# A change to a kernel

A Trainium2 kernel in Tile. Each change is traced through the code before it is run; then its result is given, and at the end why.

## The inputs

From the reference program:

~~~python
D_MODEL = 1024
BATCH = 1
SEQ = 1024
DEPTH = 2
HEAD_DIM = 64
DSW_GROUPS = ((128, 1), (512, 4), (2048, 16))
DSW_HEADS_PER_GROUP = 4
DSW_HEADS = DSW_HEADS_PER_GROUP * len(DSW_GROUPS)
SB_HEADS = D_MODEL // (4 * HEAD_DIM)
W_A = DSW_HEADS * HEAD_DIM
W_B = SB_HEADS * HEAD_DIM
OUT_A = DSW_HEADS_PER_GROUP * HEAD_DIM
OUT_B = W_B
N_IN = 3 * W_A + 3 * W_B + 2 * D_MODEL
BLOCK = 128
D_FF = 2816
CONV_WIDTH = 3
RMS_EPS = 1e-6
kernel_name = "hybrid_dilated_stickbreaking_gated_block"
_drawn_inputs = setup_inputs
def setup_inputs(seed: int = 0) -> dict:
    key = jax.random.key(seed)
    ks = jax.random.split(key, 12)
    f32 = jnp.float32
    x = jax.random.normal(ks[0], (BATCH, SEQ, D_MODEL), f32)
    norm1 = 1.0 + 0.05 * jax.random.normal(ks[1], (DEPTH, D_MODEL), f32)
    w_in = jax.random.normal(ks[2], (DEPTH, D_MODEL, N_IN), f32) * D_MODEL ** -0.5
    b_gate = 0.01 * jax.random.normal(ks[3], (DEPTH, 2 * D_MODEL), f32)
    w_br = jax.random.normal(ks[4], (DEPTH, OUT_A + OUT_B, D_MODEL), f32) * OUT_A ** -0.5
    w_o = jax.random.normal(ks[5], (DEPTH, D_MODEL, D_MODEL), f32) * D_MODEL ** -0.5
    norm2 = 1.0 + 0.05 * jax.random.normal(ks[6], (DEPTH, D_MODEL), f32)
    w_up = jax.random.normal(ks[7], (DEPTH, D_MODEL, 2 * D_FF), f32) * D_MODEL ** -0.5
    conv_w = jax.random.normal(ks[8], (DEPTH, CONV_WIDTH, D_FF), f32) * CONV_WIDTH ** -0.5
    conv_b = 0.01 * jax.random.normal(ks[9], (DEPTH, D_FF), f32)
    w_down = jax.random.normal(ks[10], (DEPTH, D_FF, D_MODEL), f32) * D_FF ** -0.5
    norm_f = 1.0 + 0.05 * jax.random.normal(ks[11], (D_MODEL,), f32)
    return {"x": x, "norm1": norm1, "w_in": w_in, "b_gate": b_gate, "w_br": w_br, "w_o": w_o,
            "norm2": norm2, "w_up": w_up, "conv_w": conv_w, "conv_b": conv_b, "w_down": w_down,
            "norm_f": norm_f}
def setup_inputs(seed=0):
    import zlib
    import numpy as np
    out = dict(_drawn_inputs(seed))
    spreads = {}
    factors = {'b_gate': 25.687, 'conv_b': 7.577}
    for name, (base, spread) in spreads.items():
        noise = np.random.default_rng([zlib.crc32(name.encode()), seed]).standard_normal(out[name].shape)
        drawn = base * np.exp(spread * noise) if base else spread * noise
        out[name] = __import__('jax').numpy.asarray(drawn.astype(out[name].dtype))
    for name, factor in factors.items():
        out[name] = (out[name] * factor).astype(out[name].dtype)
    return out
~~~

## The kernel

This version passes the check below. Parts that the changes do not touch are left out, as marked.

~~~python
import concourse.bass as bass
import concourse.tile as tile
from concourse import mybir
from concourse._compat import with_exitstack
from concourse.masks import make_identity
F32 = mybir.dt.float32
F32R = mybir.dt.float32r
I32 = mybir.dt.int32
BF16 = mybir.dt.bfloat16
AF = mybir.ActivationFunctionType
ALU = mybir.AluOpType
PSUM = bass.MemoryType.PSUM
DRAM = bass.MemoryType.DRAM
P = 128
T = 1024
D = 1024
KD = D // P
HF = 512
DFF = 2816
NF = DFF // P
W_A = 768
OFF_QA, OFF_KA, OFF_VA = 0, W_A, 2 * W_A
OFF_QB, OFF_KB, OFF_VB = 2304, 2560, 2816
OFF_G = 3072
SCALE = 0.125
FAR = 1e30
SLOPES = [2.0 ** (-8.0 * h / 12) for h in range(1, 13)]
EPS = 1e-6
GRP = 2
NRAW = 2
PT = 5
WARM = 6
RATE = (0.7, 0.85, 1.0, 0.9)
AHEAD = 200
def f32(ap):
    return ap.bitcast(F32)
@with_exitstack
def trunk_kernel(ctx, tc, x, norm1, w_in, b_gate, w_br, w_o, norm2, w_up, conv_w, conv_b, w_down, norm_f, out, depth=None, probe=None):
# ... lines 39 to 42 left out
    cp = ctx.enter_context(tc.tile_pool(name="cp", bufs=1))
    sb = ctx.enter_context(tc.tile_pool(name="sb", bufs=1))
    ps = ctx.enter_context(tc.tile_pool(name="ps", bufs=2, space=PSUM))
    dr = ctx.enter_context(tc.tile_pool(name="dr", bufs=1, space=DRAM))
    ident = cp.tile([P, P], F32, name="ident")
    make_identity(nc, ident)
    ones = cp.tile([P, 1], F32, name="ones")
    pool.memset(ones, 1.0)
    eps = cp.tile([P, 1], F32, name="eps")
    pool.memset(eps, EPS)
    zero = cp.tile([P, 1], F32, name="zero")
    pool.memset(zero, 0.0)
    mask_b = cp.tile([P, P], BF16, name="mask_b")
    base0 = cp.tile([P, 256], BF16, name="base0")
    base2 = cp.tile([P, 256], BF16, name="base2")
    def masks():
        t = [sb.tile([P, 256], F32, tag="pt", bufs=PT, name=f"msk{i}") for i in range(3)]
# ... lines 60 to 66 left out
        rem = sb.tile([P, 256], I32, tag="pt", bufs=PT, name="rem")
# ... lines 68 to 72 left out
    g1 = cp.tile([P, 1, KD], F32, name="g1")
    g2 = cp.tile([P, 1, KD], F32, name="g2")
    bg = cp.tile([P, 1, 16], F32, name="bg")
    cw = cp.tile([P, 3, NF], F32, name="cw")
    cb = cp.tile([P, 1, NF], F32, name="cb")
    def columns(dst, src, raw):
        rows = src.shape[0] * (src.shape[1] // P)
        nc.sync.dma_start(raw[:rows, :], src.rearrange("a (c p) -> (a c) p", p=P))
        yield
        pt = ps.tile([P, 512], F32, tag="t", name="pt_c")
        pe.transpose(pt[:, :rows], raw[:rows, :], ident[:rows, :rows])
        dve.tensor_copy(dst.rearrange("p a c -> p (a c)"), pt[:, :rows])
    xs = [dr.tile([P, KD, HF], F32, name=f"xs{n}") for n in range(2)]
    gs = dr.tile([KD, 2, P, 2, HF], F32, name="gs")
    dn = [dr.tile([4, T], F32, name=f"dn{i}") for i in range(2)]
    df = [dr.tile([4, T], F32, name=f"df{i}") for i in range(2)]
    def bank(tag, name):
        return ps.tile([P, 512], F32, tag=tag, name=name)
    def small(name, dtype=F32):
        return sb.tile([P, 512], dtype, tag="pt", bufs=PT, name=name)
    def big(name, dtype=F32):
        return sb.tile([P, 2, T], dtype, tag="e8", bufs=6, name=name)
    def split(hi, lo, src):
        act.copy(hi, src)
        dve.tensor_tensor(lo, src, f32(hi), ALU.subtract)
    def weights(src, cols):
        per = 512 // cols
        got = []
        src = src.rearrange("(k p) n -> p k n", p=P)
        for r in range(0, KD, per):
            raw = sb.tile([P, per, cols], F32, tag="wr", bufs=NRAW, name="w_raw")
            nc.sync.dma_start(raw, src[:, r : r + per, :])
            hi = sb.tile([P, per, cols], F32R, tag="wh", bufs=4, name="w_hi")
            lo = sb.tile([P, per, cols], F32R, tag="wl", bufs=4, name="w_lo")
            split(hi, lo, raw)
            got += [(hi[:, i, :], lo[:, i, :]) for i in range(per)]
        return got
    def product(o, pairs, first=True, last=True):
        n = len(pairs)
        quantum = 2 * 512 // o.shape[-1]
        for i, ((lh, ll), (rh, rl)) in enumerate(pairs):
            pe.matmul(o, lh, rh, start=(first and i == 0), stop=False)
            pe.matmul(o, lh, rl, start=False, stop=False)
            pe.matmul(o, ll, rh, start=False, stop=(last and i == n - 1))
            if i % quantum == quantum - 1 and i < n - 1:
                yield
    def drive(side, main, ratio, lead=0):
        due = 0.0
        for _ in range(lead):
            next(main, 0)
        for _ in side:
            due += ratio
            while due >= 1.0:
                due -= 1.0
                if next(main, 0) == 0:
                    due = -1e9
        for _ in main:
            pass
    def relay(*units, primed=False):
        if not primed:
            next(units[0])
        for i, u in enumerate(units):
            if i + 1 < len(units):
                next(units[i + 1])
            yield from u
    class Dense:
        def __init__(self):
            self.main, self.fill, self.done = [], [], set()
            self.now = self.nxt = None
            self.due = 0.0
        def choose(self):
            if self.main and self.main[0][1] <= self.done:
                name, _, gen = self.main.pop(0)
            elif self.fill:
                name, gen = None, self.fill.pop(0)
            else:
                return None
            next(gen)
            return name, gen
        def step(self):
            while True:
                if self.now is None:
                    self.now = self.nxt or self.choose()
                    if self.now is None:
                        return False
                    self.nxt = self.choose()
                if next(self.now[1], 0) != 0:
                    return True
                self.done.add(self.now[0])
                self.now = None
        def advance(self, rate):
            self.due += rate
            while self.due >= 1.0:
                self.due -= 1.0
                if not self.step():
                    self.due = 0.0
        def until(self, names):
            while not set(names) <= self.done:
                assert self.step(), (names, self.done)
        def finish(self):
            while self.step():
                pass
    def attend(dense, items):
        late = None
        for i, (name, first, rest, rate, make) in enumerate(items):
# ... lines 178 to 194 left out
            def late(f=micro[-1][1], name=name):
                f()
                dense.done.add(name)
            nxt, nmicro = [], None
            pending = items[i + 1] if i + 1 < len(items) else None
            def begin():
                nonlocal pending, nxt, nmicro
                if pending and set(pending[1]) <= dense.done:
                    nxt, nmicro = pending[4]()
                    pending = None
# ... lines 205 to 230 left out
    H = [[None, None], [None, None]]
    def h_part(n, k):
        return H[n][0][:, k, :], H[n][1][:, k, :]
    def new_h(n):
        H[n] = [
            sb.tile([P, KD, HF], F32R, tag=f"hh{n}", name=f"hh{n}"),
            sb.tile([P, KD, HF], F32R, tag=f"hl{n}", name=f"hl{n}"),
        ]
    X = [None, None]
    def new_x(n):
        X[n] = sb.tile([P, KD, HF], F32, tag=f"x{n}", name=f"x{n}")
    ACC = [None, None]
    def norm_add(n, e):
        if e == 0:
            ACC[n] = sb.tile([P, 2, HF], F32, tag="ql", bufs=2, name="nrm")
        acc, sq = ACC[n][:, 0, :], ACC[n][:, 1, :]
        act.activation(sq if e else acc, X[n][:, e, :], AF.Square)
        if e:
            pool.tensor_tensor(acc, acc, sq, ALU.add)
    def norm(n, gain):
        acc = ACC[n][:, 0, :]
        ss = sb.tile([P, 8], F32, tag="ss", bufs=2, name="ss")
        yield
        tot = bank("t", "nrm_t")
        for c in range(4):
            pe.matmul(tot[:, c : c + 1], acc[:, c * P : (c + 1) * P], ones, start=True, stop=True, skip_group_check=True)
        yield
        act.activation(ss[:, 0:4], tot[:, 0:4], AF.Sqrt, bias=eps[:, 0:1], scale=1.0 / D)
        dve.reciprocal(ss[:, 4:8], ss[:, 0:4])
        yield
        rb = bank("t", "nrm_b")
        for c in range(4):
            pe.matmul(rb[:, c * P : (c + 1) * P], ss[:, 4 + c : 5 + c].to_broadcast([P, P]), ident, start=True, stop=True, skip_group_check=True)
        yield
        new_h(n)
        for e in range(KD):
            hf = small("hf")
            dve.scalar_tensor_tensor(hf, X[n][:, e, :], gain[:, e : e + 1], rb, ALU.mult, ALU.mult)
            hi, lo = H[n][0][:, e, :], H[n][1][:, e, :]
            act.copy(hi, hf)
            (pool if e % 2 else dve).tensor_tensor(lo, hf, f32(hi), ALU.subtract)
            if e < KD - 1:
                yield
    R = {}
    def values(key, l, off, tag, tiled):
        w = weights(w_in[l][:, off : off + 256], 256)
        yield
        vt = R[key] = sb.tile([P, 8, 4, P], F32R, tag=tag, name="v_" + tag)
# ... lines 279 to 296 left out
    def view(t, tiled, n):
        if tiled:
            return t.rearrange("p (r n j) -> p n r j", r=4, n=2)[:, n, :, :]
        return t[:, n * HF : (n + 1) * HF]
    def grid(o, tiled):
        return o.rearrange("p (j r) -> p r j", r=4) if tiled else o
    def keys_half(kt, w, n, tiled):
        o = bank("ps", "k_ps")
        yield from product(o, [(w[k], h_part(n, k)) for k in range(KD)])
        og = grid(o, tiled)
        ka, kb = view(kt[:, 0, :], tiled, n), view(kt[:, 1, :], tiled, n)
        act.copy(ka[0:64], og[0:64])
        act.copy(kb[64:128], og[64:128])
        dve.tensor_tensor(ka[64:128], og[0:64], f32(ka[0:64]), ALU.subtract)
        dve.tensor_tensor(kb[0:64], og[64:128], f32(kb[64:128]), ALU.subtract)
        yield
    def queries_half(q, w, n, tiled, scale):
        qt, ql = q
        o = bank("ps", "q_ps")
        yield from product(o, [(w[k], h_part(n, k)) for k in range(KD)])
        og = grid(o, tiled)
        qa, qb, qv = (view(a, tiled, n) for a in (qt[:, 0, :], qt[:, 1, :], ql))
        for q2, src in ((qa, og[0:64]), (qb, og[64:128])):
            act.mul(q2[0:64], src, scale)
            act.mul(q2[64:128], src, scale)
        dve.scalar_tensor_tensor(qv[0:64], og[0:64], scale, f32(qa[0:64]), ALU.mult, ALU.subtract)
        dve.scalar_tensor_tensor(qv[64:128], og[64:128], scale, f32(qb[64:128]), ALU.mult, ALU.subtract)
        yield
    def keys(key, l, off, tiled):
        w = weights(w_in[l][:, off : off + P], P)
        yield
        kt = R[key] = big("kt", F32R)
        for n in range(2):
            yield from keys_half(kt, w, n, tiled)
    def queries(key, l, off, tiled, scale):
        w = weights(w_in[l][:, off : off + P], P)
        yield
        q = R[key] = (big("qt", F32R), sb.tile([P, T], F32R, tag="ql", bufs=2, name="ql"))
        for n in range(2):
            yield from queries_half(q, w, n, tiled, scale)
    def keys_queries(kk, kq, l, offk, offq, scale):
        wk = weights(w_in[l][:, offk : offk + P], P)
        wq = weights(w_in[l][:, offq : offq + P], P)
        yield
        kt = R[kk] = big("kt", F32R)
        q = R[kq] = (big("qt", F32R), sb.tile([P, T], F32R, tag="ql", bufs=2, name="ql"))
        for n in range(2):
            yield from keys_half(kt, wk, n, False)
            yield from queries_half(q, wq, n, False, scale)
    def scores(o, s, q, k, qs, ks):
        qt, ql = q
        r = slice(64 * s, 64 * s + 64)
        pe.matmul(o, qt[:, s, qs], k[:, s, ks], start=True, stop=False, skip_group_check=True)
        pe.matmul(o, ql[r, qs], k[r, s, ks], start=False, stop=True, skip_group_check=True)
    def parts(src, n, name):
        hi, lo = small(name + "h", F32R), small(name + "l", F32R)
        with tc.high_priority(offset=AHEAD):
            split(hi[:, :n], lo[:, :n], src[:, :n])
        return hi, lo
    def fold(dst, o):
        n = o.shape[-1]
        tmp = small("fold")
        with tc.high_priority(offset=AHEAD):
            act.copy(tmp[0:64, :n], o[64:128, :])
            dve.tensor_tensor(dst, o[0:64, :], tmp[0:64, :n], ALU.add)
    def stick_item(pr, s, qp):
# ... lines 363 to 367 left out
        def score(a):
            i = 2 * qp + a
            L = P * (i + 1)
            bt = rows[a] = sb.tile([P, T], F32, tag="p4", bufs=4, name="beta")
# ... lines 372 to 385 left out
        def blocks(kb):
            return [(j, a) for j in range(2) for a in range(2) if kb + j <= 2 * qp + a]
        def turn(kb):
            tp = bank("t", "sb_t")
            todo = blocks(kb)
            for c, (j, a) in enumerate(todo):
                pe.transpose(tp[:, c * P : c * P + P], rows[a][:, (kb + j) * P : (kb + j + 1) * P], ident)
            shared[kb] = parts(tp, len(todo) * P, "sb")
# ... lines 394 to 413 left out
    def near_item(pr, s):
        if s == 0:
            R["st0", pr] = sb.tile([P, 2, 2, 8], F32, tag="st0", bufs=2, name="st0")
        if "on" not in R:
            R["on"] = big("on")
        q, k, vt, on, st = R["q0", pr], R["k0", pr], R["v0"], R["on"], R["st0", pr]
        slot = 2 * pr + s
        got, shared = {}, {}
        def score(m):
            if m == 0:
                shared["bias"] = sb.tile([P, 512], F32, tag="bias", name="bias0")
                dve.tensor_scalar(shared["bias"][:, 0:256], base0, SLOPES[slot], None, ALU.mult)
            if m % 2 == 0:
                got[m // 2] = sb.tile([P, T], F32, tag="p4", bufs=4, name="p0")
# ... lines 428 to 435 left out
            for b, c, zz in todo:
                pp = got[b // 4][:, 256 * (b % 4) + c : 256 * (b % 4) + 256]
                nm = st[:, 0, s, b : b + 1]
                dve.tensor_tensor_reduce(pp, zz, shared["bias"][:, c:256], 1.0, 3e38, ALU.add, ALU.min, nm)
                act.activation(pp, pp, AF.Exp, bias=nm, scale=-1.0, accum_out=st[:, 1, s, b : b + 1])
        def turn(i, some):
            tp = bank("t", "t0")
            w = 0
            for kb, bs in some:
                for b in bs:
                    col = 256 * (b % 4) + (P if b == kb else 0)
                    pe.transpose(tp[:, w * P : (w + 1) * P], got[b // 4][:, col : col + P], ident)
                    w += 1
            shared[i] = parts(tp, w * P, "p0")
        def apply(i, some, n, first, last):
# ... lines 451 to 466 left out
            if last:
                fold(on[64 * s : 64 * s + 64, pr, n * HF : (n + 1) * HF], o)
                if s == 1 and n == 1:
                    tp = bank("t", "st0_t")
                    pe.transpose(tp[0:32, 0:P], st.rearrange("p a s b -> p (a s b)"), ident)
                    row = sb.tile([32, P], F32, tag="pt", bufs=PT, name="st0_r")
# ... lines 473 to 489 left out
    def tok_view(d):
        return d.rearrange("c (n j r) -> j c n r", n=2, r=4)
    def far_item(pr, s, r, share):
        slot = 2 * pr + s
        qk = [(R["q1", pr], R["k1", pr]), (R["q2", pr], R["k2", pr])]
        if s == 0 and r == 0:
            R["st1", pr] = sb.tile([P, 2, 2, 2, 4], F32, tag="st1", bufs=2, name="st1")
            R["ot", pr] = None
        st = R["st1", pr]
        shared = {}
        def score():
            if r == 0:
                bias = share["bias"] = sb.tile([P, 2, 256], F32, tag="bias", name="bias1")
                dve.tensor_scalar(bias[:, 0, :], base0, 4.0 * SLOPES[4 + slot], None, ALU.mult)
                dve.tensor_scalar(bias[:, 1, :], base2, 4.0 * SLOPES[8 + slot], None, ALU.mult)
            bias = share["bias"]
            pt = shared["p"] = sb.tile([P, T], F32, tag="p4", bufs=4, name="p1")
            z0, z1 = bank("s", "z10"), bank("s", "z11")
            for g, (q, k) in enumerate(qk):
                scores(z0[:, P * g : P * g + P], s, q, k, slice(256 * r, 256 * r + P), slice(256 * r, 256 * r + P))
            for g, (q, k) in enumerate(qk):
                scores(z1[:, 256 * g : 256 * g + 256], s, q, k, slice(256 * r + P, 256 * r + 256), slice(256 * r, 256 * r + 256))
            for n in range(2):
                flat = pt[:, 256:768] if n else pt[:, 0:256]
                if n:
                    zz, pp, bb = z1, flat, bias.rearrange("p g c -> p (g c)")
                else:
                    zz, pp, bb = z0[:, 0:256].rearrange("p (g c) -> p g c", g=2), flat.rearrange("p (g c) -> p g c", g=2), bias[:, :, P:256]
                nm = st[:, 0, s, n, r : r + 1]
                dve.tensor_tensor_reduce(pp, zz, bb, 1.0, 3e38, ALU.add, ALU.min, nm)
                act.activation(flat, flat, AF.Exp, bias=nm, scale=-1.0, accum_out=st[:, 1, s, n, r : r + 1])
        def turn(g):
            pt = shared["p"]
            tp = bank("t", "t1")
            pe.transpose(tp[:, 0:P], pt[:, P * g : P * g + P], ident)
            pe.transpose(tp[:, P : 2 * P], pt[:, 256 + 256 * g : 384 + 256 * g], ident)
            pe.transpose(tp[:, 2 * P : 3 * P], pt[:, 384 + 256 * g : 512 + 256 * g], ident)
            shared[g] = parts(tp, 384, "p1")
        def apply(g):
            if r % 2 == 0 and g == 0:
                share["o"] = bank("o", "o1")
            o, oc, vt = share["o"], 256 * (r % 2), R["v1" if g == 0 else "v2"]
            for p in (0, 1):
                pe.matmul(o[:, oc : oc + 256], vt[:, r, slot, :], shared[g][p][:, 0:256], start=(r % 2 == 0 and g == 0 and p == 0), stop=False, skip_group_check=True)
            for p in (0, 1):
                pe.matmul(o[:, oc + P : oc + 256], vt[:, 4 + r, slot, :], shared[g][p][:, 256:384], start=False, stop=(r % 2 == 1 and g == 1 and p == 1), skip_group_check=True)
            if r % 2 == 1 and g == 1:
                if R["ot", pr] is None:
                    R["ot", pr] = sb.tile([P, T], F32, tag="ot", name="ot")
                fold(R["ot", pr][64 * s : 64 * s + 64, 512 * (r // 2) : 512 * (r // 2) + 512], o)
                if s == 1 and r == 3:
                    join(pr)
        return [score], [(lambda g=g: turn(g), lambda g=g: apply(g)) for g in range(2)]
    def join(pr):
        st, on, ot = R["st1", pr], R["on"], R["ot", pr]
        sn = sb.tile([P, 2, 2, 2, 4], F32, tag="sn", bufs=1, name="sn")
        nc.sync.dma_start(sn.rearrange("j a s n r -> j (a s) n r"), tok_view(dn[pr]))
        nat, far_ = (t.rearrange("j a s n r -> j a (s n r)") for t in (sn, st))
        w = sb.tile([P, 6, 16], F32, tag="sw", bufs=1, name="sw")
        f = sb.tile([P, 2, 16], F32, tag="sf", bufs=1, name="sf")
        dve.tensor_tensor(w[:, 0, :], nat[:, 0, :], far_[:, 0, :], ALU.min)
        dve.tensor_tensor(w[:, 1, :], w[:, 0, :], nat[:, 0, :], ALU.subtract)
        dve.tensor_tensor(w[:, 2, :], w[:, 0, :], far_[:, 0, :], ALU.subtract)
        act.activation(w[:, 1:3, :], w[:, 1:3, :], AF.Exp)
        dve.tensor_tensor(w[:, 3, :], w[:, 1, :], nat[:, 1, :], ALU.mult)
        dve.tensor_tensor(w[:, 4, :], w[:, 2, :], far_[:, 1, :], ALU.mult)
        dve.tensor_tensor(w[:, 3, :], w[:, 3, :], w[:, 4, :], ALU.add)
        dve.reciprocal(w[:, 5, :], w[:, 3, :])
        dve.tensor_tensor(f[:, 0, :], w[:, 1, :], w[:, 5, :], ALU.mult)
        dve.tensor_tensor(f[:, 1, :], w[:, 2, :], w[:, 5, :], ALU.mult)
        nc.sync.dma_start(tok_view(df[pr]), f.rearrange("j a (s n r) -> j (a s) n r", s=2, n=2))
        fn = sb.tile([P, T], F32, tag="p4", bufs=4, name="fn")
        ft = sb.tile([P, T], F32, tag="p4", bufs=4, name="ft")
        for a, t in enumerate((fn, ft)):
            for s in range(2):
                nc.sync.dma_start(t[64 * s : 64 * s + 64, :], df[pr][2 * a + s, :].partition_broadcast(64))
        dve.tensor_tensor(on[:, pr, :], on[:, pr, :], fn, ALU.mult)
        for n in range(2):
            src = ot.rearrange("p (r n j) -> p n j r", r=4, n=2)[:, n]
            fv = ft.rearrange("p (n j r) -> p n j r", n=2, r=4)[:, n]
            dve.tensor_tensor(fv, src, fv, ALU.mult)
        dve.tensor_tensor(on[:, pr, :], on[:, pr, :], ft, ALU.add)
    def gate(l, c):
        ab, e = c % 2, c // 2
        cc = ab * KD + e
        w = weights(w_in[l][:, OFF_G + cc * P : OFF_G + (cc + 1) * P], P)
        yield
        for n in range(2):
            o = bank("ps", "g_ps")
            yield from product(o, [(w[k], h_part(n, k)) for k in range(KD)])
            t = small("gt")
            act.activation(t, o, AF.Identity, bias=bg[:, 0, cc : cc + 1])
            nc.sync.dma_start(gs[e, n, :, ab, :], t)
            yield
    def wo_chunk(l, n, e):
        w = weights(w_o[l][:, e * P : (e + 1) * P], P)
        yield
        o = bank("ps", "o_ps")
        yield from product(o, [(w[k], h_part(n, k)) for k in range(KD)])
        dve.tensor_tensor(X[n][:, e, :], X[n][:, e, :], o, ALU.add)
        norm_add(n, e)
        yield
    def residual_in():
        for n in range(2):
            for c in range(4):
                xr = sb.tile([P, T], F32, tag="ot", name="xr")
                t0 = n * HF + c * P
                nc.sync.dma_start(xr, xin[t0 : t0 + P, :])
                for e0 in (0, 4):
                    yield
                    tp = bank("ps", "x_t")
                    for e in range(4):
                        pe.transpose(tp[:, e * P : (e + 1) * P], xr[:, (e0 + e) * P : (e0 + e + 1) * P], ident)
                    act.copy(X[n][:, e0 : e0 + 4, c * P : (c + 1) * P], tp.rearrange("p (e t) -> p e t", e=4))
    def mixer(l, pending):
        R.clear()
        if l == 0:
            masks()
        vectors = setup(l)
        next(vectors)
        if l == 0:
            head = relay(values("vb", l, OFF_VB, "x0", False), keys_queries(("kb", 0), ("qb", 0), l, OFF_KB, OFF_QB, SCALE))
        else:
            head = relay(keys_queries(("kb", 0), ("qb", 0), l, OFF_KB, OFF_QB, SCALE), values("vb", l, OFF_VB, "x0", False))
        drive(pending, head, 2.0 if l == 0 else 0.7, 0 if l == 0 else 2)
        for _ in vectors:
            pass
        dense = Dense()
        dense.fill = [gate(l, c) for c in range(16)]
        def kq(name, pr, after, off, tiled, scale):
            offk, offq = (OFF_KB, OFF_QB) if name == "b" else (OFF_KA, OFF_QA)
            return [
                (None, after, keys(("k" + name, pr), l, offk + off, tiled)),
                (name + str(pr), after, queries(("q" + name, pr), l, offq + off, tiled, scale)),
            ]
        dense.main = [
            *kq("b", 1, set(), P, False, SCALE),
            ("v0", set(), values("v0", l, OFF_VA, "x1", False)),
            *kq("0", 0, {"B07s"}, 0, False, -SCALE),
            *kq("0", 1, {"B17s"}, P, False, -SCALE),
            ("v1", {"B17"}, values("v1", l, OFF_VA + 256, "x0", True)),
            *kq("1", 0, {"N01s"}, 256, True, -SCALE),
            *kq("2", 0, {"N11s"}, 512, True, -SCALE),
            ("v2", {"N11"}, values("v2", l, OFF_VA + 512, "x1", True)),
            *kq("1", 1, {"T07s"}, 256 + P, True, -SCALE),
            *kq("2", 1, {"T07s"}, 512 + P, True, -SCALE),
        ]
        items = []
        for pr in range(2):
            for i in range(8):
                needs = ["b1"] if pr else []
                items.append((f"B{pr}{i}", needs, [], RATE[0], lambda pr=pr, i=i: stick_item(pr, i // 4, i % 4)))
        for pr in range(2):
            for s in range(2):
                items.append((f"N{pr}{s}", [f"0{pr}"], ["v0"], RATE[1], lambda pr=pr, s=s: near_item(pr, s)))
        for pr in range(2):
            share = {}
            for i in range(8):
                if i % 4 == 0:
                    share = {}
                items.append((f"T{pr}{i}", [f"1{pr}", f"2{pr}"], ["v1", "v2"], RATE[2 + pr], lambda pr=pr, i=i, share=share: far_item(pr, i // 4, i % 4, share)))
        attend(dense, items)
        dense.finish()
        on, ob = R["on"], R["ob"]
        for n in range(2):
            new_x(n)
            if l:
                nc.sync.dma_start(X[n], xs[n])
        oh = {}
        for nm, src in (("b", ob), ("a", on)):
            hi, lo = big("oh_" + nm, F32R), big("ol_" + nm, F32R)
            for n in range(2):
                for c in range(2):
                    sl = slice(n * HF, (n + 1) * HF)
                    split(hi[:, c, sl], lo[:, c, sl], src[:, c, sl])
            oh[nm] = (hi, lo)
        todo = [(n, e) for n in range(2) for e in range(KD)]
        gts, wbs, late = {}, [], []
        def gate_in(i):
            if i < len(todo):
                n, e = todo[i]
                gt = gts[i] = sb.tile([P, 2, HF], F32, tag="p4", bufs=4, name="gin")
                nc.sync.dma_start(gt, gs[e, n])
                act.activation(gt, gt, AF.Sigmoid)
        def branch_in(i):
            if i < len(todo):
                e, wb = todo[i][1], big("br_w", F32R)
                for q in range(2):
                    raw = sb.tile([P, 2, 256], F32, tag="wr", bufs=NRAW, name="br_raw")
                    nc.sync.dma_start(raw, w_br[l].rearrange("(k p) n -> p k n", p=P)[:, 2 * q : 2 * q + 2, e * P : (e + 2) * P])
                    split(*(wb[:, h, 512 * q : 512 * q + 512].rearrange("p (k n) -> p k n", k=2) for h in range(2)), raw)
                wbs.append([[wb[:, h, 512 * q : 512 * q + 512].rearrange("p (k n) -> p k n", k=2) for h in range(2)] for q in range(2)])
        def merged(n, e, m):
            split(H[n][0][:, e, :], H[n][1][:, e, :], m)
        residual = residual_in() if l == 0 else iter(())
        wo = [wo_chunk(l, n, e) for n in range(2) for e in range(KD)]
        next(wo[0])
        next(residual, None)
        branch_in(0)
        for i in range(3):
            gate_in(i)
        for i, (n, e) in enumerate(todo):
            sl = slice(n * HF, (n + 1) * HF)
            if e == 0:
                new_h(n)
            if e % 2 == 0:
                wb = wbs.pop(0)
                branch_in(i + 2)
            gt = gts.pop(i)
            ec = slice((e % 2) * P, (e % 2 + 1) * P)
            for ab, nm in enumerate("ab"):
                o = bank("st"[ab], "br_ps")
                (wh, wl), (xh, xl) = wb[ab], oh[nm]
                for _ in product(o, [((wh[:, c, ec], wl[:, c, ec]), (xh[:, c, sl], xl[:, c, sl])) for c in range(2)]):
                    pass
                dve.tensor_tensor(gt[:, ab, :], gt[:, ab, :], o, ALU.mult)
            m = small("mrg")
            pool.tensor_tensor(m, gt[:, 0, :], gt[:, 1, :], ALU.add)
            late.append((n, e, m))
            if len(late) > 1:
                merged(*late.pop(0))
            gate_in(i + 3)
            next(residual, None)
        merged(*late.pop(0))
        for _ in residual:
            pass
        drive(norm(0, g2[:, 0, :]), relay(*wo, primed=True), 2.5, 36)
        return norm(1, g2[:, 0, :])
    def ffn(l, pending, final):
        G, W = {}, {}
        def conv(j, n, o, halo):
            tap = [cw[:, i, j : j + 1] for i in range(3)]
            c = small("cv")
            act.activation(c, o, AF.Identity, bias=cb[:, 0, j : j + 1], scale=tap[2])
            dve.scalar_tensor_tensor(c[:, 1:], o[:, 0 : HF - 1], tap[1], c[:, 1:], ALU.mult, ALU.add)
            dve.scalar_tensor_tensor(c[:, 2:], o[:, 0 : HF - 2], tap[0], c[:, 2:], ALU.mult, ALU.add)
            if n == 0:
                dve.tensor_copy(halo, o[:, HF - 2 : HF])
            else:
                dve.scalar_tensor_tensor(c[:, 0:1], halo[:, 1:2], tap[1], c[:, 0:1], ALU.mult, ALU.add)
                dve.scalar_tensor_tensor(c[:, 0:2], halo, tap[0], c[:, 0:2], ALU.mult, ALU.add)
            act.activation(c, c, AF.Gelu)
            return c
        def begin(j):
            G[j] = big("gt", F32R)
            return sb.tile([P, 2], F32, tag="halo", bufs=2, name="halo")
        def part(j, vv, n, w, cs, halo):
            o = bank("s" if vv else "ps", "u_ps")
            yield from product(o, [(w[k], h_part(n, k)) for k in range(KD)])
            if vv == 0:
                cs[n] = conv(j, n, o, halo)
            else:
                sl = slice(n * HF, (n + 1) * HF)
                dve.tensor_tensor(cs[n], cs[n], o, ALU.mult)
                split(G[j][:, 0, sl], G[j][:, 1, sl], cs[n])
            yield
        def up_weights(j, vv):
            return weights(w_up[l][:, vv * DFF + j * P : vv * DFF + (j + 1) * P], P)
        def up_first():
            w = [up_weights(0, 0), up_weights(0, 1)]
            yield
            halo, cs = begin(0), {}
            for n in range(2):
                for vv in range(2):
                    yield from part(0, vv, n, w[vv], cs, halo)
        def up(j, vv, cs={}):
            w = up_weights(j, vv)
            yield
            if vv == 0:
                cs["halo"] = begin(j)
            for n in range(2):
                yield from part(j, vv, n, w, cs, cs["halo"])
        def wdown(j, i):
            if i < 2:
                hi = sb.tile([P, D], F32R, tag="p4", bufs=4, name="wd_hi")
                lo = sb.tile([P, D], F32R, tag="p4", bufs=4, name="wd_lo")
            else:
                both = big("wd", F32R)
                hi, lo = both[:, 0, :], both[:, 1, :]
            for c in (slice(0, 512), slice(512, 1024)):
                raw = sb.tile([P, 512], F32, tag="wr", bufs=NRAW, name="wd_raw")
                nc.sync.dma_start(raw, w_down[l][j * P : (j + 1) * P, c])
                split(hi[:, c], lo[:, c], raw)
            W[j] = (hi, lo)
        def down(js, n, e, sub=slice(0, HF)):
            ec = slice(e * P, (e + 1) * P)
            sl = slice(n * HF + sub.start, n * HF + sub.stop)
            o = bank("t" if e % 2 else "o", "d_ps")[:, : sub.stop - sub.start]
            for _ in product(o, [((W[j][0][:, ec], W[j][1][:, ec]), (G[j][:, 0, sl], G[j][:, 1, sl])) for j in js]):
                pass
            dve.tensor_tensor(X[n][:, e, sub], X[n][:, e, sub], o, ALU.add)
        sizes = [GRP] * ((NF - 4) // GRP) + [4]
        groups, at = [], 0
        for z in sizes:
            groups.append(list(range(at, at + z)))
            at += z
        def down_all(js):
            for i, j in enumerate(js):
                wdown(j, i)
            yield
            for n in range(2):
                for e in range(KD):
                    down(js, n, e)
                    yield
        units = [up_first()]
        for gi, js in enumerate(groups):
            for i, j in enumerate(js):
                if j:
                    units += [up(j, 0), up(j, 1)]
                if i == 0 and gi:
                    units.append(down_all(groups[gi - 1]))
        drive(pending, relay(*units), 0.7, 2)
        for i, j in enumerate(groups[-1]):
            wdown(j, i)
        return final(down, groups[-1])
    def enter(l):
        def go(down, js):
            for e in range(KD):
                down(js, 0, e)
                norm_add(0, e)
            nc.sync.dma_start(xs[0], X[0])
            def second():
                for e in range(KD):
                    down(js, 1, e)
                    norm_add(1, e)
                    yield
            drive(norm(0, g1[:, 0, :]), second(), 0.7, 2)
            nc.sync.dma_start(xs[1], X[1])
            return norm(1, g1[:, 0, :])
        return go
    def leave(down, js):
        gf = sb.tile([P, D], F32, tag="ot", name="gf")
        nc.sync.dma_start(gf, norm_f.partition_broadcast(P))
        def quarter(u):
            for e in range(KD):
                down(js, u // 2, e, slice(256 * (u % 2), 256 * (u % 2) + 256))
                yield
        def store(u):
            for c in range(2):
                n, t0 = u // 2, 256 * (u % 2) + c * P
                ss = sb.tile([P, 8], F32, tag="ss", bufs=2, name="ss")
                y = sb.tile([P, 2, HF], F32, tag="ql", bufs=2, name="y")
                tps = []
                for d2 in range(2):
                    tp = bank("s" if c else "ps", "y_t")
                    for d in range(4):
                        pe.transpose(tp[:, d * P : (d + 1) * P], X[n][:, 4 * d2 + d, t0 : t0 + P], ident)
                    act.activation(y[:, d2, :], tp, AF.Square, accum_out=ss[:, d2 : d2 + 1])
                    tps.append(tp)
                    yield
                dve.tensor_tensor(ss[:, 2:3], ss[:, 0:1], ss[:, 1:2], ALU.add)
                act.activation(ss[:, 3:4], ss[:, 2:3], AF.Sqrt, bias=eps[:, 0:1], scale=1.0 / D)
                dve.reciprocal(ss[:, 4:5], ss[:, 3:4])
                for d2 in range(2):
                    dve.scalar_tensor_tensor(y[:, d2, :], tps[d2], ss[:, 4:5], gf[:, d2 * HF : (d2 + 1) * HF], ALU.mult, ALU.mult)
                nc.sync.dma_start(yout[n * HF + t0 : n * HF + t0 + P, :], y.rearrange("p a b -> p (a b)"))
        for _ in quarter(0):
            pass
        for u in range(1, 4):
            g = quarter(u)
            next(g)
            next(g)
            drive(store(u - 1), g, 1.0)
        for _ in store(3):
            pass
    def first():
        gb = sb.tile([P, T], F32, tag="ot", name="gb")
        warm = sb.tile([P, 8], F32, tag="ss", bufs=2, name="warm")
        act.activation(warm[:, 0:1], eps, AF.Sqrt)
        wp = bank("t", "warm")
        for _ in range(WARM):
            pe.matmul(wp[:, 0:P], ident, ident, start=True, stop=True)
        for n in range(2):
            new_h(n)
            for c in range(4):
                t0 = n * HF + c * P
                xr = sb.tile([P, T], F32, tag="p4", bufs=4, name="xr")
                nc.sync.dma_start(xr, xin[t0 : t0 + P, :])
                if n == 0 and c == 0:
                    nc.sync.dma_start(gb, norm1[0].partition_broadcast(P))
                sq = sb.tile([P, T], F32, tag="ql", bufs=2, name="xsq")
                ss = sb.tile([P, 8], F32, tag="ss", bufs=2, name="ss")
                act.activation(sq, xr, AF.Square, accum_out=ss[:, 0:1])
                act.activation(ss[:, 1:2], ss[:, 0:1], AF.Sqrt, bias=eps[:, 0:1], scale=1.0 / D)
                dve.reciprocal(ss[:, 2:3], ss[:, 1:2])
                for e0 in (0, 4):
                    hd = slice(e0 * P, (e0 + 4) * P)
                    dve.scalar_tensor_tensor(xr[:, hd], xr[:, hd], ss[:, 2:3], gb[:, hd], ALU.mult, ALU.mult)
                    tp = bank("s", "x_t")
                    for e in range(4):
                        pe.transpose(tp[:, e * P : (e + 1) * P], xr[:, (e0 + e) * P : (e0 + e + 1) * P], ident)
                    tv = tp.rearrange("p (e t) -> p e t", e=4)
                    hi, lo = (h[:, e0 : e0 + 4, c * P : (c + 1) * P] for h in H[n])
                    split(hi, lo, tv)
                yield
    def setup(l):
        todo = [(g2, norm2[l : l + 1]), (bg, b_gate[l : l + 1]), (cw, conv_w[l]), (cb, conv_b[l : l + 1])]
        if l + 1 < depth:
            todo.append((g1, norm1[l + 1 : l + 2]))
        raw = big("raw_c").rearrange("p a (b c) -> p (a b) c", c=P)
        todo = [columns(d, s, raw[:, i, :]) for i, (d, s) in enumerate(todo)]
        for t in todo:
            next(t)
        yield
        for t in todo:
            for _ in t:
                pass
        yield
    with tc.manual_schedule(engines={mybir.EngineType.PE}):
        pending = first()
        next(pending)
        for l in range(depth):
            pending = mixer(l, pending)
            pending = ffn(l, pending, enter(l + 1) if l + 1 < depth else leave)
_INS = ["x", "norm1", "w_in", "b_gate", "w_br", "w_o", "norm2", "w_up", "conv_w", "conv_b", "w_down", "norm_f"]
def kernel(**inputs):
# ... lines 906 to 910 left out
    for name in _INS:
        a = np.ascontiguousarray(inputs[name])
        arrays[f"in_{name}_dram"] = a
        args.append(nc.dram_tensor(f"in_{name}_dram", a.shape, mybir.dt.from_np(a.dtype), kind="ExternalInput").ap())
    args.append(nc.dram_tensor("out_0_dram", (1, T, D), F32, kind="ExternalOutput").ap())
# ... lines 916 to 920 left out
~~~

## The check

Each version is built for the chip and then run in the instruction-level simulator with its race detector on. The run must end, and the outputs must be finite and agree with the reference within bounds. A version can fail by a data race, a semaphore race, a deadlock, NaN or inf, wrong values, a read of memory that it has not written, or a refusal by the build. The simulator fills memory that was never written with NaN and refuses most reads of bytes that still belong to an earlier tile. Tile gives a tile its slot at its first write; tiles of one tag take their slots in the order in which the code first writes them, while other ready work may be reordered; a deadlock over slots is found when the kernel is built.

## Change 1, to the kernel above

~~~diff
--- before.py
+++ after.py
@@ -592,7 +592,7 @@
     def residual_in():
         for n in range(2):
             for c in range(4):
-                xr = sb.tile([P, T], F32, tag="ot", name="xr")
+                xr = sb.tile([P, T], F32, tag="ql", bufs=2, name="xr")
                 t0 = n * HF + c * P
                 nc.sync.dma_start(xr, xin[t0 : t0 + P, :])
                 for e0 in (0, 4):
@@ -702,7 +702,8 @@
                 (wh, wl), (xh, xl) = wb[ab], oh[nm]
                 for _ in product(o, [((wh[:, c, ec], wl[:, c, ec]), (xh[:, c, sl], xl[:, c, sl])) for c in range(2)]):
                     pass
-                dve.tensor_tensor(gt[:, ab, :], gt[:, ab, :], o, ALU.mult)
+                with tc.high_priority(offset=AHEAD):
+                    dve.tensor_tensor(gt[:, ab, :], gt[:, ab, :], o, ALU.mult)
             m = small("mrg")
             pool.tensor_tensor(m, gt[:, 0, :], gt[:, 1, :], ALU.add)
             late.append((n, e, m))
@@ -716,7 +717,7 @@
         drive(norm(0, g2[:, 0, :]), relay(*wo, primed=True), 2.5, 36)
         return norm(1, g2[:, 0, :])
     def ffn(l, pending, final):
-        G, W = {}, {}
+        G, W, S = {}, {}, {}
         def conv(j, n, o, halo):
             tap = [cw[:, i, j : j + 1] for i in range(3)]
             c = small("cv")
@@ -730,78 +731,188 @@
                 dve.scalar_tensor_tensor(c[:, 0:2], halo, tap[0], c[:, 0:2], ALU.mult, ALU.add)
             act.activation(c, c, AF.Gelu)
             return c
+        def gated(j, n, c, v):
+            dve.tensor_tensor(c, c, v, ALU.mult)
+            sl = slice(n * HF, (n + 1) * HF)
+            split(G[j][0][:, sl], G[j][1][:, sl], c)
         def begin(j):
-            G[j] = big("gt", F32R)
-            return sb.tile([P, 2], F32, tag="halo", bufs=2, name="halo")
+            if j < NF - 2:
+                G[j] = [sb.tile([P, T], F32R, tag="p4", bufs=4, name="g") for _ in range(2)]
+            else:
+                both = big("g", F32R)
+                G[j] = [both[:, i, :] for i in range(2)]
         def part(j, vv, n, w, cs, halo):
             o = bank("s" if vv else "ps", "u_ps")
             yield from product(o, [(w[k], h_part(n, k)) for k in range(KD)])
             if vv == 0:
                 cs[n] = conv(j, n, o, halo)
             else:
-                sl = slice(n * HF, (n + 1) * HF)
-                dve.tensor_tensor(cs[n], cs[n], o, ALU.mult)
-                split(G[j][:, 0, sl], G[j][:, 1, sl], cs[n])
+                gated(j, n, cs[n], o)
             yield
         def up_weights(j, vv):
             return weights(w_up[l][:, vv * DFF + j * P : vv * DFF + (j + 1) * P], P)
-        def up_first():
-            w = [up_weights(0, 0), up_weights(0, 1)]
-            yield
-            halo, cs = begin(0), {}
-            for n in range(2):
-                for vv in range(2):
-                    yield from part(0, vv, n, w[vv], cs, halo)
-        def up(j, vv, cs={}):
-            w = up_weights(j, vv)
-            yield
-            if vv == 0:
-                cs["halo"] = begin(j)
-            for n in range(2):
-                yield from part(j, vv, n, w, cs, cs["halo"])
-        def wdown(j, i):
-            if i < 2:
-                hi = sb.tile([P, D], F32R, tag="p4", bufs=4, name="wd_hi")
-                lo = sb.tile([P, D], F32R, tag="p4", bufs=4, name="wd_lo")
-            else:
-                both = big("wd", F32R)
-                hi, lo = both[:, 0, :], both[:, 1, :]
+        def up_plain(j, order, extra):
+            w = {order[0][0]: up_weights(j, order[0][0])}
+            yield
+            begin(j)
+            halo, cs = sb.tile([P, 2], F32, tag="halo", bufs=2, name="halo"), {}
+            for i, (vv, n) in enumerate(order):
+                if vv not in w:
+                    w[vv] = up_weights(j, vv)
+                also = extra.get(i, iter(()))
+                for _ in part(j, vv, n, w[vv], cs, halo):
+                    next(also, None)
+                    yield
+                for _ in also:
+                    pass
+        def half(n, k):
+            return [(H[n][0][:, 4 * k + i, :], H[n][1][:, 4 * k + i, :]) for i in range(4)]
+        def whole(dst, parts_):
+            pool.tensor_tensor(dst, f32(parts_[0]), f32(parts_[1]), ALU.add)
+        def sums_1():
+            for t in (3, 1, 2):
+                hi, lo = big("t_hi", F32R), big("t_lo", F32R)
+                S[t] = [tuple(x.rearrange("p a (b c) -> p (a b) c", c=HF)[:, i, :] for x in (hi, lo)) for i in range(4)]
+            for i in range(4):
+                p = sb.tile([P, 2, HF], F32, tag="ql", bufs=2, name="t_p")
+                q = sb.tile([P, 2, HF], F32, tag="ql", bufs=2, name="t_q")
+                b11, b12, b22 = p[:, 0, :], p[:, 1, :], q[:, 0, :]
+                whole(b22, half(1, 1)[i])
+                whole(b12, half(1, 0)[i])
+                dve.tensor_tensor(b22, b22, b12, ALU.subtract)
+                split(*S[3][i], b22)
+                yield
+                whole(b11, half(0, 0)[i])
+                dve.tensor_tensor(b12, b12, b11, ALU.subtract)
+                split(*S[1][i], b12)
+                yield
+                dve.tensor_tensor(b11, b22, b11, ALU.add)
+                split(*S[2][i], b11)
+                yield
+        def sums_2():
+            S[4] = half(1, 0)
+            for i in range(4):
+                p = sb.tile([P, 2, HF], F32, tag="ql", bufs=2, name="t_p")
+                b21, t2 = p[:, 0, :], p[:, 1, :]
+                whole(b21, half(0, 1)[i])
+                whole(t2, S[2][i])
+                dve.tensor_tensor(b21, b21, t2, ALU.subtract)
+                split(*S[4][i], b21)
+                yield
+        def piece(src):
+            hi = sb.tile([P, 512], F32R, tag="wh", bufs=4, name="w_hi")
+            lo = sb.tile([P, 512], F32R, tag="wl", bufs=4, name="w_lo")
+            split(hi, lo, src)
+            return hi, lo
+        def seven(o, w, b, first, last):
+            for i, (rh, rl) in enumerate(b):
+                c = slice(i * P, (i + 1) * P)
+                pe.matmul(o, w[0][:, c], rh, start=(first and i == 0), stop=False, skip_group_check=True)
+                pe.matmul(o, w[0][:, c], rl, start=False, stop=False, skip_group_check=True)
+                pe.matmul(o, w[1][:, c], rh, start=False, stop=(last and i == 3), skip_group_check=True)
+                if i == 1:
+                    yield
+        def up(j):
+            def src(vv):
+                return w_up[l][:, vv * DFF + j * P : vv * DFF + (j + 1) * P].rearrange("(k p) n -> p k n", p=P)
+            ra = sb.tile([P, 2, 512], F32, tag="ql", bufs=2, name="up_a")
+            nc.sync.dma_start(ra.rearrange("p a (k n) -> p (a k) n", n=P), src(0))
+            rv = []
+            for h in range(2):
+                rv.append(sb.tile([P, 512], F32, tag="wr", bufs=NRAW, name="up_v"))
+                nc.sync.dma_start(rv[h].rearrange("p (k n) -> p k n", n=P), src(1)[:, 4 * h : 4 * h + 4, :])
+            a11, a12, a21, a22 = ra[:, 0, :], ra[:, 1, :], rv[0], rv[1]
+            w1 = piece(a11)
+            s3 = sb.tile([P, 512], F32, tag="bias", name="up_s")
+            pool.tensor_tensor(s3, a11, a21, ALU.subtract)
+            pool.tensor_tensor(a21, a21, a22, ALU.add)
+            pool.tensor_tensor(a11, a21, a11, ALU.subtract)
+            w6 = piece(a11)
+            yield
+            begin(j)
+            halo = sb.tile([P, 2], F32, tag="halo", bufs=2, name="halo")
+            c11, b1 = bank("ps", "u_c11"), bank("s", "u_p6")
+            yield from seven(c11, w1, half(0, 0), True, True)
+            u2 = small("u2")
+            act.copy(u2, c11)
+            w5 = piece(a21)
+            yield
+            yield from seven(b1, w6, S[2], True, True)
+            dve.tensor_tensor(u2, u2, b1, ALU.add)
+            w7 = piece(s3)
+            yield
+            b2, b3 = bank("ps", "u_c12"), bank("s", "u_c21")
+            yield from seven(b2, w5, S[1], True, True)
+            w2 = piece(a12)
+            yield
+            yield from seven(b3, w7, S[3], True, True)
+            c22 = small("c22")
+            dve.tensor_tensor(c22, u2, b3, ALU.add)
+            dve.tensor_tensor(c22, c22, b2, ALU.add)
+            pool.tensor_tensor(a12, a12, a11, ALU.subtract)
+            w3 = piece(a12)
+            yield
+            yield from seven(c11, w2, half(0, 1), False, True)
+            ca = conv(j, 0, c11, halo)
+            w4 = piece(a22)
+            yield
+            yield from seven(b2, w3, half(1, 1), False, True)
+            c12 = small("c12")
+            dve.tensor_tensor(c12, u2, b2, ALU.add)
+            cc = conv(j, 1, c12, halo)
+            yield
+            yield from seven(b3, w4, S[4], False, True)
+            dve.tensor_tensor(u2, u2, b3, ALU.add)
+            gated(j, 0, ca, u2)
+            gated(j, 1, cc, c22)
+            yield
+        def wdown(j):
+            both = big("wd", F32R)
+            hi, lo = both[:, 0, :], both[:, 1, :]
             for c in (slice(0, 512), slice(512, 1024)):
                 raw = sb.tile([P, 512], F32, tag="wr", bufs=NRAW, name="wd_raw")
                 nc.sync.dma_start(raw, w_down[l][j * P : (j + 1) * P, c])
                 split(hi[:, c], lo[:, c], raw)
-            W[j] = (hi, lo)
+            W[j] = [[x[:, h * 512 : (h + 1) * 512] for x in (hi, lo)] for h in range(2)]
         def down(js, n, e, sub=slice(0, HF)):
-            ec = slice(e * P, (e + 1) * P)
+            ec = slice((e % 4) * P, (e % 4 + 1) * P)
             sl = slice(n * HF + sub.start, n * HF + sub.stop)
             o = bank("t" if e % 2 else "o", "d_ps")[:, : sub.stop - sub.start]
-            for _ in product(o, [((W[j][0][:, ec], W[j][1][:, ec]), (G[j][:, 0, sl], G[j][:, 1, sl])) for j in js]):
+            pairs = []
+            for j in js:
+                wh, wl = W[j][e // 4]
+                pairs.append(((wh[:, ec], wl[:, ec]), (G[j][0][:, sl], G[j][1][:, sl])))
+            for _ in product(o, pairs):
                 pass
             dve.tensor_tensor(X[n][:, e, sub], X[n][:, e, sub], o, ALU.add)
-        sizes = [GRP] * ((NF - 4) // GRP) + [4]
-        groups, at = [], 0
-        for z in sizes:
-            groups.append(list(range(at, at + z)))
-            at += z
         def down_all(js):
-            for i, j in enumerate(js):
-                wdown(j, i)
-            yield
-            for n in range(2):
-                for e in range(KD):
-                    down(js, n, e)
-                    yield
-        units = [up_first()]
-        for gi, js in enumerate(groups):
-            for i, j in enumerate(js):
-                if j:
-                    units += [up(j, 0), up(j, 1)]
-                if i == 0 and gi:
-                    units.append(down_all(groups[gi - 1]))
+            def load(c):
+                raw = sb.tile([P, 2, 512], F32, tag="ot", name="wd_raw")
+                nc.sync.dma_start(raw, w_down[l][js[0] * P : (js[0] + 2) * P, c * 512 : (c + 1) * 512].rearrange("(j p) n -> p j n", p=P))
+                for i, j in enumerate(js):
+                    W.setdefault(j, {})[c] = piece(raw[:, i, :])
+            load(0)
+            yield
+            for c in range(2):
+                if c == 0:
+                    load(1)
+                for n in range(2):
+                    for e in range(4 * c, 4 * c + 4):
+                        down(js, n, e)
+                        yield
+        units = [
+            up_plain(0, [(0, 0), (1, 0), (0, 1), (1, 1)], {}),
+            up_plain(1, [(0, 0), (0, 1), (1, 1), (1, 0)], {0: (one := sums_1()), 1: one, 3: sums_2()}),
+        ]
+        for j in range(2, NF):
+            units.append(up(j))
+            if j % 2 == 0 and j < NF - 2:
+                units.append(down_all([j - 2, j - 1]))
         drive(pending, relay(*units), 0.7, 2)
-        for i, j in enumerate(groups[-1]):
-            wdown(j, i)
-        return final(down, groups[-1])
+        last = list(range(NF - 4, NF))
+        for j in last:
+            wdown(j)
+        return final(down, last)
     def enter(l):
         def go(down, js):
             for e in range(KD):
~~~

### Trace

1. The hunks in order.
 - `residual_in`: `xr` moves from tag "ot" to "ql" (`bufs=2`, 4 KiB per partition).
 - The branch product: the `gt` multiply goes under `tc.high_priority`.
 - `ffn` state: adds `S`, `gated`, and a `begin` that puts G in "p4" for j < 20 and in "e8" after that.
 - `up_plain` replaces `up_first`/`up` for j = 0, 1 and loads the second weight half lazily ("wr", "wh", "wl").
 - `sums_1`/`sums_2`: S in "e8" (six tiles), temporaries `p`, `q` in "ql", and H[1] chunks 0..3 overwritten.
 - `piece`, `seven`, `up(j)`: a seven-product scheme with "ql" (`ra`), "wr", "bias", "wh"/"wl", "pt", and banks "ps" and "s".
 - `wdown`, `down`, `down_all`, `units`: new weight layout ("e8", "ot", "wh"/"wl") and a new order.

2. `residual_in`. Each `xr` is written by its DMA and read by eight transposes, and the tag's former shape is also 4 KiB. In the mixer, `norm_add` takes "ql" for `nrm` only at the ends of the `wo_chunk` units. The residual is drained by `for _ in residual: pass` before `drive(norm(0...` runs them, while `next(wo[0])` only loads weights. No hold crosses here. The priority hint on `gt` alters scheduling order, not dependencies: closed.

3. Is the algebra right? With A11, A12 the gate halves in k and A21, A22 the value halves:
 - `a21 + a22` is S1, `a21 - a11` is then S2, `s3 = a11 - a21` is taken before the overwrite, and `a12 - a11` is A12 − S2.
 - On the H side, T3 = B22 − B12, T1 = B12 − B11, T2 = T3 + B11, T4 = B21 − T2.
 - `u2` = P1 + P6, `c22` = u2 + P7 + P5, `c12` = u2 + P5 + P3, `c11` = P1 + P2, and the last `u2` = P1 + P6 + P7 + P4, each matching its block.
 
 The values are correct if everything runs.

4. Is the second accumulation into `c11`, `b2`, `b3` with `first=False` sound? The Trainium skill's PSUM page says a matmul without the first flag adds where the written bit is set, and that the stop flag has no observable effect. Each bank belongs to one tile, so no other group's first flag clears those bits between the halves. The interim reads by `act.copy(u2, c11)` are ordered by Tile's tracking. Pool operands in `whole` and `up` are SBUF only. Closed.

5. Does `sums_2` destroy H[1] chunks too early? Unit 1 has order `(0, 0), (0, 1), (1, 1), (1, 0)` and `sums_2` at index 3, so both n = 1 parts have been emitted, and index 3 reads H[0]. `sums_1` is exhausted at index 0 by `for _ in also: pass`. Safe in emission order.

6. Does unit 0 read H[1] before `norm(1)` emits it? A part has four yields (`quantum` = 2, three inside plus one). Lead 2 plus about seven steps for eleven side yields is nine, so the ninth step reaches part (0, 1) and reads chunks 0 and 1. By then the side is at least at e = 5. Written first: closed.

7. The weight slots for unit 0. `weights(src, 128)` has per = 4, so it takes two "wh" and two "wl" tiles; each tag has `bufs=4`. `relay` runs `next(units[0])`, so `w = {order[0][0]: up_weights(0, 0)}` takes wh tiles 1 and 2. Then, before any of unit 0's products, `next(units[i + 1])` primes `up_plain(1)`, which takes tiles 3 and 4. All four are held.

8. Unit 0's order is `(0, 0), (1, 0), (0, 1), (1, 1)` as (vv, n). At i = 1, `if vv not in w` calls `up_weights(0, 1)`, which needs tiles 5 and 6. Can one of 1..4 be released first? Tiles 1 and 2 are read again at i = 2, part (0, 1). Tiles 3 and 4 are read only in unit 1. PE runs in written order under `tc.manual_schedule(engines={mybir.EngineType.PE})`, so the matmuls of i = 1 stand before those of i = 2. The i = 1 matmuls need tile 5, tile 5 needs the release of 1 or 2, and that release needs the i = 2 matmuls. This is a cycle. The removed `up_first` avoided it, since it took both weight halves before unit 1 was primed.

9. Is there slack in the pool, such as a free slot? `"wh", bufs=4` is written at both `weights` and `piece`, and a tag's slots are shared by its tiles. Any earlier wh tiles still live would only tighten the count. The cycle holds.

10. The "ql" slots, independently. When unit 1 starts, `relay` primes `up(2)`: `ra` is written by DMA in "ql", one of two slots. It is held until `piece(a12)` after `a12 - a11`, late in `up(2)`. Unit 1 then runs `sums_1`, which needs `p` and `q` live together: `whole(b22, ...)` writes q and takes the second slot, and `whole(b12, ...)` writes p and needs a third. q cannot end before `dve.tensor_tensor(b22, b22, b12, ...)`, which reads p.

11. Could `ra` be released first? That needs w3, the sixth piece of `up(2)`. Its wh slot needs earlier pieces consumed: w6 is read by `seven(b1, w6, S[2], ...)`, and S[2] comes from `sums_1`. Two wh slots also go to `load(0)`, primed before `up(2)` runs on. So w3 waits on PE, PE waits on S[2], and S[2] waits on the slot `ra` holds. This is a second cycle, again with no way out on any schedule that keeps the PE order.

12. The "p4" slots: G[0] and G[1] hold four, and G[2] is written at the end of `up(2)`, waiting for `down_all([0, 1])`, the next unit but for priming. Its PE work needs no G[2], so this one resolves. For "e8", S holds six and G[20] waits for the last P6, P5 or P7 of `up(21)`. Those precede `c12` and need only u2 and c22 from "pt" while ca and cc of j = 20 are held (five slots): it resolves.

13. `down_all` `load(1)` waits on pieces of c = 0, whose eight products come first in PE order. It resolves.

14. Weighing. The arithmetic, the PSUM groups and the H[1] overwrite are in order. Two slot cycles are certain under the fixed PE order, the earliest over "wh"/"wl" in unit 0 and another over "ql" in unit 1. The forecast is a deadlock over slots, found at the build before any value is computed.

Verdict before the run: it deadlocks (chance of passing: 4 in 100).

### Result

The version deadlocked.

~~~text
DeadlockException: Deadlock detected!
Tile wd_raw_7504 (needed by I-7505, InstDMACopy from kernel.py::891) is waiting for a slot of tag 'ot' of pool 'sb' (bufs=1); all of that tag's slots are held by wd_raw_7336.
Tile w_hi_6972 (needed by I-6974, InstTensorCopy from kernel.py::96) is waiting for a slot of tag 'wh' of pool 'sb' (bufs=4); all of that tag's slots are held by w_hi_6895, w_hi_6901, w_hi_6907, w_hi_6913.
Tile up_v_7100 (needed by I-7101, InstDMACopy from kernel.py::823) is waiting for a slot of tag 'wr' of pool 'sb' (bufs=2); all of that tag's slots are held by w_raw_6970, w_raw_6976.
Tile t_p_7132 (needed by I-7135, InstTensorTensor from kernel.py::771) is waiting for a slot of tag 'ql' of pool 'sb' (bufs=2); all of that tag's slots are held by t_q_7133, up_a_7098.
If the tiles on a line above must be live at the same time, raise bufs= for their tag or give some of them another tag.
  line 1027, in kernel: with tile.TileContext(nc) as tc:
~~~

## Trying a fix

Step 8 found the `wh` cycle: `w_hi_6972` waits on 6895, 6901, 6907, 6913; `up_v_7100` queues behind it. Step 10 found `ql`: `t_p_7132` against `t_q_7133`, `up_a_7098`. Priming `up(4)` before `up(3)` likewise places `w6` before the pieces that free `bias` and `wr`.

~~~diff
--- before.py
+++ after.py
@@ -753,11 +753,9 @@
             return weights(w_up[l][:, vv * DFF + j * P : vv * DFF + (j + 1) * P], P)
         def up_plain(j, order, extra):
-            w = {order[0][0]: up_weights(j, order[0][0])}
+            w = [up_weights(j, vv) for vv in range(2)]
             yield
             begin(j)
             halo, cs = sb.tile([P, 2], F32, tag="halo", bufs=2, name="halo"), {}
             for i, (vv, n) in enumerate(order):
-                if vv not in w:
-                    w[vv] = up_weights(j, vv)
                 also = extra.get(i, iter(()))
                 for _ in part(j, vv, n, w[vv], cs, halo):
@@ -816,4 +814,5 @@
             def src(vv):
                 return w_up[l][:, vv * DFF + j * P : vv * DFF + (j + 1) * P].rearrange("(k p) n -> p k n", p=P)
+            yield
             ra = sb.tile([P, 2, 512], F32, tag="ql", bufs=2, name="up_a")
             nc.sync.dma_start(ra.rearrange("p a (k n) -> p (a k) n", n=P), src(0))
@@ -829,5 +828,4 @@
             pool.tensor_tensor(a11, a21, a11, ALU.subtract)
             w6 = piece(a11)
-            yield
             begin(j)
             halo = sb.tile([P, 2], F32, tag="halo", bufs=2, name="halo")
~~~

Unit 0 takes its four `wh` tiles before unit 1 queues. Every `up` now writes its tiles after the preceding unit, so `ra` follows the sums, and `s3` and `up_v` follow their predecessors' last pieces. While `load(0)` holds two `wh` slots, seven pieces rotate through the other two in PE order. `pt` peaks at five, and G[20] takes a slot that S[2] frees. No space is added. The remaining risk is an uncounted hold or a numerical fault the deadlock hid. Chance of passing: 82 in 100.

The patched version passed the check.

The pass confirms that no slot cycle is left and that the values hold in the simulator; it was not run on a chip. The patch cures the fault. The `up(3)`–`up(4)` hold was argued from the code, and no run tested it alone. Given up are the lazy second half and the early place of each `up`'s loads and first pieces. A `yield` for even `j` and the last `j` would likely suffice, since odd ones up to 19 follow `down_all`.

## Why change 1 failed

The deciding rule comes from the check and the code: tiles of one tag take slots in written order, a slot is held until its tile's last use, and PE keeps written order. A tile primed for the next unit therefore closes a ring where the current unit's tiles still need a slot of its tag, no other slot of that tag can come free for them, and the primed tile cannot be written, or cannot end, until those tiles are used. Before the change, `up_first` took both weight halves ahead of the next prime, and `up` primed only weights, with nothing from "ql", "bias" or "p4".

On a chip. The build stops while the instructions are being ordered, so no program exists and nothing reaches a chip.

The trace in hindsight. Steps 7 and 8 decided it, and steps 10 and 11 found the second ring; the message shows the waits of both, and that the second would close without the first follows from the code. Step 14 stopped at these two, and the trace did not follow consecutive `up` units, where the next unit's primed `w6` would stand before the current unit's remaining pieces in "wh" order. It also missed a ring over "wr" in unit 1: the lazy `weights` there need the two slots that the primed `up_v` tiles of `up(2)` hold until `w5` and `w4`, and these pieces stand after the lazy tiles in "wh" order.

Step 13 cleared the `load(1)` wait taken alone; the "ot" line in the message is likely that tag stuck behind "wh", not a ring of its own. The algebra of step 3, the bank reuse of step 4 and the late turns of step 12 were not reached by the failing build. The patched version leaves those lines as they were, and it passed.

To carry over. When a change loads one operand lazily inside a generator whose successor is already primed, count the slots of that tag held by both units, and check in the fixed PE order whether any holder can end before the lazy tile is needed. Count likewise the temporaries that share a tag with a tile primed for the next unit.
